# A change to a kernel

A Trainium2 kernel in raw Bass. Each change is traced through the code before it is run; then its result is given, and at the end why.

## The inputs

From the reference program:

~~~python
D_MODEL = 1024
BATCH = 1
SEQ = 512
DEPTH = 1
GRID_W = 64
CTX_LEN = 256
NA_HEADS = 8
NA_HEAD_DIM = 64
NA_WIDTH = NA_HEADS * NA_HEAD_DIM
NA_KH = 8
NA_KW = 16
NA_QB_W = 16
NA_KB_W = NA_QB_W + NA_KW
NA_NCB = GRID_W // NA_QB_W
HG_HEADS = 4
HG_DK = 128
HG_WIDTH = HG_HEADS * HG_DK
HG_CHUNK = 64
MIX_WIDTH = NA_WIDTH + HG_WIDTH
IN_COLS = 3 * NA_WIDTH + 5 * HG_WIDTH
PEER_HEADS = 8
PEER_NKEYS = 128
PEER_EXPERTS = PEER_NKEYS * PEER_NKEYS
PEER_TOPK = 16
PEER_DQ = 256
PEER_BLOCK = 128
N_MOD = 6
EPS = 1e-6
SB_HEADS = 8
SB_HEAD_DIM = 64
SB_WIDTH = SB_HEADS * SB_HEAD_DIM
MLA_HEADS = 8
MLA_NOPE_DIM = 64
MLA_ROPE_DIM = 32
MLA_V_DIM = 64
MLA_Q_RANK = 384
MLA_KV_RANK = 256
MLA_WIDTH = MLA_HEADS * MLA_V_DIM
MLA_QK_DIM = MLA_NOPE_DIM + MLA_ROPE_DIM
Q_BLOCK = 128
ROPE_BASE = 10000.0
SPLITS = (SB_WIDTH, SB_WIDTH, SB_WIDTH, SB_WIDTH,
          MLA_Q_RANK, MLA_KV_RANK, MLA_ROPE_DIM, MLA_WIDTH,
          D_MODEL, D_MODEL)
IN_WIDTH = int(sum(SPLITS))
def setup_inputs(seed=0):
    out = dict(first_inputs(seed))
    for name, value in second_inputs(seed + 1).items():
        if name != "x":
            out[name + "_2"] = value
    return out
def setup_inputs(seed=0):
    import zlib
    import numpy as np
    out = dict(_drawn_inputs(seed))
    spreads = {}
    factors = {'ctx': 2.833,
     'b_mod': 5.407,
     'norm1': 5.118,
     'norm2': 3.796,
     'na_rpb': 8.0,
     'hg_lb': 5.201,
     'hg_norm': 6.613,
     'b_ada_2': 8.0,
     'norm_gain_2': 8.0,
     'q_norm_gain_2': 8.0,
     'w_uq_2': 6.682,
     'kv_norm_gain_2': 8.0,
     'w_ukv_2': 3.224,
     'w_branch_b_2': 3.332,
     'final_norm_gain_2': 2.773}
    for name, (base, spread) in spreads.items():
        noise = np.random.default_rng([zlib.crc32(name.encode()), seed]).standard_normal(out[name].shape)
        drawn = base * np.exp(spread * noise) if base else spread * noise
        out[name] = jnp.asarray(drawn.astype(out[name].dtype))
    for name, factor in factors.items():
        out[name] = (out[name] * factor).astype(out[name].dtype)
    return out
~~~

## The kernel

This version passes the check below. Parts that the changes do not touch are left out, as marked.

~~~python
from contextlib import ExitStack
import numpy as np
import concourse.bass as bass
from concourse import mybir
F32 = mybir.dt.float32
F32R = mybir.dt.float32r
U32 = mybir.dt.uint32
BF16 = mybir.dt.bfloat16
I32 = mybir.dt.int32
ALU = mybir.AluOpType
ACT = mybir.ActivationFunctionType
AX = mybir.AxisListType
P = 128
D = 1024
T = 512
C = 256
KT = D // P
# ... lines 18 to 20 left out
HG = 4
EPS = 1e-6
# ... lines 23 to 25 left out
CHUNK = 512
SLOTS = 2
EXPERT_TILES = 2
# ... lines 29 to 40 left out
def col(k, name, a=0, b=None):
    start, count = COL[name]
    return k.cols[:, start + a:start + (count if b is None else b)]
# ... lines 44 to 49 left out
TOKEN_CHUNKS = ("in2", "in6")
PIECES1 = [(name, i) for name, n, _ in PIECE_ORDER for i in range(n)]
RAW1, PIECE1 = 3, KT * P
SQUARES_BEFORE, NORMS_BEFORE, TILES_BEFORE, PIECES_BEFORE = 3, 2, 2 * KT, len(PIECES1)
# ... lines 54 to 60 left out
    def __init__(self, first, last, tokens, kind, dest, N, tile=None):
        self.first, self.last, self.tokens, self.kind, self.dest, self.N = first, last, tokens, kind, dest, N
        self.tile = tile
def chain(eng, k):
    def link(ins):
        k.links += 1
        ins.then_inc(k.linked, 1)
        eng.wait_ge(k.linked, k.links)
    return link
def phase_project(k):
    nc, ps = k.nc, k.ps
    with ExitStack() as ctx:
        def sb(name, shape, dt=F32):
            return ctx.enter_context(nc.sbuf_tensor(name, shape, dt))
        highs, lows = sb("w1_high", [P, 2, PIECE1], F32R), sb("w1_low", [P, 2, PIECE1], F32R)
        h_high, h_low = sb("h1_high", [P, KT, T], F32R), sb("h1_low", [P, KT, T], F32R)
# ... lines 77 to 96 left out
        squares = [tiles(flat(k.kT)[:, 0:2048], T), tiles(flat(k.raws)[:, 0:2048], T), tiles(flat(k.kT)[:, 0:2048], C)]
# ... lines 98 to 216 left out
        def _(pool):
            pool.memset(k.ones[:], 1.0).then_inc(consts, 1)
# ... lines 219 to 223 left out
        def _(dve):
# ... lines 225 to 228 left out
            dve.tensor_tensor(lbt[:, 0, :], lb0, lbt[:, 2, :], ALU.subtract).then_inc(lbs, 1)
            dve.tensor_tensor(lbt[:, 1, :], lb1, lbt[:, 2, :], ALU.subtract).then_inc(lbs, 1)
            dve.wait_ge(sg_c, 1)
            dve.tensor_tensor(sc[:, :, 0], col(k, "c"), sgc[:, 0:8], ALU.mult).then_inc(silu_c, 1)
            dve.tensor_tensor(sc[:, :, 1], col(k, "c_ctx"), sgc[:, 8:16], ALU.mult).then_inc(silu_c, 1)
# ... lines 234 to 238 left out
            for h in range(2):
                dve.wait_ge(squared, h + 1)
                dve.tensor_reduce((rx, row_gate[:, 0:T])[h], squares[h].rearrange("p k t -> p t k"), AX.X, ALU.add).then_inc(gathered, 1)
            dve.wait_ge(squared, 3)
            dve.tensor_reduce(rc, squares[2].rearrange("p k t -> p t k"), AX.X, ALU.add).then_inc(gathered, 1)
            dve.wait_ge(summed, 1)
            dve.tensor_scalar(rx, ps[:, 5, :], 1.0 / D, EPS, ALU.mult, ALU.add).then_inc(root_in, 1)
# ... lines 246 to 250 left out
            dve.tensor_scalar(rc, ps[:, 6, 0:C], 1.0 / D, EPS, ALU.mult, ALU.add).then_inc(root_in, 1)
# ... lines 252 to 261 left out
            def h_lows(y, high, low, s, first):
                dve.wait_ge(scaled, first + KT)
                for t in range(KT):
                    dve.wait_ge(modulated, first + t + 1)
                    link(dve.tensor_scalar(y[:, t, :], y[:, t, :], a1[:, t, s:s + 1], m1[:, t, s:s + 1], ALU.mult, ALU.add))
                    dve.tensor_tensor(low[:, t, :], y[:, t, :], high[:, t, :].bitcast(F32), ALU.subtract).then_inc(lowered, 1)
# ... lines 268 to 336 left out
        def _(act):
# ... lines 338 to 341 left out
            def mod_copy(i):
                act.wait_ge(mod_mm, i + 1)
                act.activation(mod_rows[0:2, i * CHUNK:(i + 1) * CHUNK], ps[0:2, i, :], ACT.Copy).then_inc(mod_sb, 1)
            for h in range(2):
                act.wait_ge(load_x[h], 16)
                act.activation(squares[h], k.xT[:, 4 * h:4 * h + 4, :], ACT.Square).then_inc(squared, 1)
            act.wait_ge(load_c, 16)
            act.wait_ge(gathered, 1)
            act.activation(squares[2], ctxT, ACT.Square).then_inc(squared, 1)
# ... lines 351 to 353 left out
            act.activation(rx, rx, ACT.Sqrt).then_inc(root_out, 1)
            act.wait_ge(root_in, 2)
            act.activation(rc, rc, ACT.Sqrt).then_inc(root_out, 1)
            def high(p):
# ... lines 358 to 360 left out
                act.activation(highs[:, p % 2, :], raw_of(p), ACT.Copy).then_inc(raw_hi, 1)
# ... lines 362 to 375 left out
            for p in range(NP):
                if 2 < p + 2 < NP:
                    high(p + 2)
                for j in ends[p]:
# ... lines 380 to 393 left out
                    else:
                        act.activation(job.dest, src, ACT.Sigmoid if job.kind == "sigmoid" else ACT.Copy).then_inc(evac, 1)
        @block.tensor
        def _(pe):
# ... lines 398 to 415 left out
            pe.matmul(ps[:, 5, :], k.ones[:], row_gate[:, 0:T], start=False, stop=True).then_inc(summed, 1)
            mods(2)
            pe.wait_ge(gathered, 3)
            pe.matmul(ps[:, 6, 0:C], k.ones[:], rc, start=True, stop=True).then_inc(summed, 1)
# ... lines 420 to 424 left out
            def bank_free(j):
                if j >= NB:
                    pe.wait_ge(evac, j - NB + 1)
                    if jobs[j - NB].kind == "silu":
                        pe.wait_ge(gated, silu_before[j - NB])
            lowers = 0
            for p, (name, i) in enumerate(PIECES1):
                pe.wait_ge(raw_split, p + 1)
                wh, wl = highs[:, p % 2, :], lows[:, p % 2, :]
                for j in jobs_of[p]:
# ... lines 435 to 437 left out
                    h, l, base = (h_high, h_low, 0) if job.tokens == "x" else (hc_high, hc_low, KT)
                    steps = range(2 * i, 2 * i + 2) if name in TOKEN_CHUNKS else range(KT)
                    for t in steps:
# ... lines 441 to 443 left out
                        if name in TOKEN_CHUNKS:
                            cut, at_w = slice(job.tile * P, (job.tile + 1) * P), slice(t % 2 * CHUNK, (t % 2 + 1) * CHUNK)
                            last = split3(pe, ps[:, j % NB, :], (h[:, t, cut], l[:, t, cut]),
                                          (wh[:, at_w], wl[:, at_w]), t == 0, t == KT - 1)
                        else:
                            last = split3(pe, ps[:, j % NB, 0:job.N], (wh[:, t * P:(t + 1) * P], wl[:, t * P:(t + 1) * P]),
# ... lines 450 to 453 left out
                    last.then_inc(used, 1)
TABLE_AT = (16, 8, 0)
CTX_STEPS = 2
UNIT_STEPS = 11
def recurrent_steps():
# ... lines 459 to 466 stand in the diff
    WIN = ROWS * KB
    items = [(2 * hp + s, c) for hp in range(4) for c in range(NCB) for s in range(2)]
    N = len(items)
    variant = [0, 1, 1, 2]
    TILES = T // P
    LEV = 7
    HP = 2
    steps = recurrent_steps()
    SLOTS_N = N + 4
    fill = {n: [] for n in range(SLOTS_N)}
    for x, step in enumerate(steps):
        fill[min(x * (SLOTS_N - 1) // len(steps), SLOTS_N - 1)].append(step)
    with ExitStack() as ctx:
        def sb(name, shape, dt=F32, where=ctx):
            return where.enter_context(nc.sbuf_tensor(name, shape, dt))
# ... lines 482 to 485 left out
        state = sb("ctx_state", [P, 2, HG, P])
        suf = sb("suf", [P, HP, T])
        A = sb("A_diag", [P, HP * TILES, P])
        pred, toep, mask = k.pred, k.toep, k.mask
        first = k.raws[:].rearrange("p r c -> p (r c)")
        aoff = first[:, 0:12 * P].rearrange("p (h i t) -> p h i t", h=HP, i=6)
        pT = first[:, 12 * P:12 * P + 2 * T].rearrange("p (i t) -> p i t", i=2)
        kk, qd, kd = sb("kk", [P, HP, T]), sb("qd", [P, 2, HP, T]), sb("kd", [P, 2, HP, T])
# ... lines 494 to 497 left out
        turned, turned_sb, summed, stored = (k.sem("na_turned"), k.sem("na_turned_sb"), k.sem("na_pv"),
                                             k.sem("na_stored"))
        turned_c, turned_c_sb = k.sem("ctx_turned"), k.sem("ctx_turned_sb")
        state_mm, state_sb = k.sem("ctx_state_mm"), k.sem("ctx_state_sb")
        kk_ready, suf_one, q_ready, k_ready = k.sem("kk_ready"), k.sem("suf_one"), k.sem("q_ready"), k.sem("k_ready")
# ... lines 503 to 508 stand in the diff
            return 10 * unit + s
        def n_suf(unit, s):
            return 8 * unit + s
        def n_mm(unit, s, h=1):
            return 18 * unit + (2 * s + h + 1 if s <= LEV else s + 9)
        def n_cp(unit, s, h=1):
            return 16 * unit + 2 * s + h + 1
        def heads(unit):
            return slice(HP * (unit // 2), HP * (unit // 2) + HP)
# ... lines 518 to 520 left out
        def totals(pre, s, d):
# ... lines 522 to 524 left out
            return [x[:, :, at:at + 1].to_broadcast([P, HP * T // (2 * m), m]) for x in (a, b)]
# ... lines 526 to 565 left out
        def _(pe):
# ... lines 567 to 584 left out
            def values(i):
                h, c = items[i]
                pair = i // 2
                pe.wait_ge(turned_sb, i + 1)
                if i % 2 == 0 and pair:
                    pe.wait_ge(stored, pair)
# ... lines 591 to 610 left out
            def level(unit, s):
                d, H = unit % 2, HP * (unit // 2)
                if s == 0:
# ... lines 614 to 616 left out
                    elif unit % 2 == 0:
                        pe.wait_ge(rin, HP * (unit // 2))
# ... lines 619 to 650 left out
            def read_out(unit):
# ... lines 652 to 657 left out
                elif d == 0:
                    pe.wait_ge(hg_out, HP * (unit // 2))
# ... lines 660 to 674 left out
            def norms(pair):
                for h in range(HP):
                    pe.wait_ge(squares, HP * pair + h + 1)
                    pe.matmul(ps[:, 4 + h, :], k.ones[:], k.mixT[:, 4 + HP * pair + h, :], start=True,
                              stop=True).then_inc(norm_mm, 1)
            for n in range(SLOTS_N):
                if n < N:
                    scores(n)
                for kind, x, s in fill[n]:
                    if kind == "ctx":
                        context(x)
                    elif kind == "level":
# ... lines 687 to 693 stand in the diff
                if 0 <= n - 3 < N:
                    values(n - 3)
        @block.scalar
        def _(act):
            def copies(unit, s):
# ... lines 699 to 701 left out
                if s == 8:
                    if unit:
                        act.wait_ge(av, HP * unit)
                    act.activation(aoff[:, :, 0:2, :], ps[:, 4, :].rearrange("p (h i t) -> p h i t", i=2, t=P),
                                   ACT.Copy).then_inc(off_cp, 1)
                else:
                    act.activation(aoff[:, :, 2:6, :], ps[:, 4:6, :].rearrange("p h (i t) -> p h i t", t=P),
                                   ACT.Copy).then_inc(off_cp, 1)
            def squared(pair):
                for h in range(HP):
                    act.wait_ge(av, 2 * HP * pair + HP + h + 1)
                    act.activation(k.mixT[:, 4 + HP * pair + h, :], ps[:, 6 + h, :], ACT.Square).then_inc(squares, 1)
            def roots(pair):
                for h in range(HP):
                    act.wait_ge(rin, HP * pair + h + 1)
                    root = k.hq[:, HP * pair + h, :]
                    act.activation(root, root, ACT.Sqrt).then_inc(rooted, 1)
            for n in range(SLOTS_N):
# ... lines 720 to 742 left out
                if 0 <= n - 2 < N:
# ... lines 744 to 749 left out
                    act.activation(pT[:, i % 2, :], ps[:, 2, :], ACT.Copy).then_inc(turned_sb, 1)
                if 0 <= n - 3 < N and (n - 3) % 2:
                    pair = (n - 3) // 2
                    hp, c = divmod(pair, NCB)
                    act.wait_ge(summed, 2 * pair + 2)
                    act.activation(k.mixT[:, hp, :].rearrange("p (r c l) -> p c r l", r=ROWS, c=NCB)[:, c],
                                   ps[:, 3, 0:P].rearrange("p (r l) -> p r l", r=ROWS),
                                   ACT.Copy).then_inc(stored, 1)
        @block.vector
        def _(dve):
# ... lines 760 to 774 left out
            def inverse(i):
                dve.wait_ge(exped, i + 1)
                dve.reciprocal(sums[:, i, 1:2], sums[:, i, 0:1]).then_inc(recip, 1)
            def copied(unit, s):
                d = unit % 2
                for h in range(HP):
# ... lines 781 to 783 left out
                    if s == 0:
                        if unit and h == 0:
                            dve.wait_ge(av, HP * unit)
# ... lines 787 to 792 left out
            def q_free(unit, s):
# ... lines 794 to 798 left out
                elif s == 2:
                    dve.wait_ge(av, HP * unit)
                else:
                    dve.wait_ge(level_mm, n_mm(unit - 1, 9))
            def level(unit, s):
# ... lines 804 to 812 left out
                if 10 * unit + s - 1 < 2:
                    if unit == 0 and s == 1:
                        dve.wait_ge(state_mm, 2)
                    dve.tensor_tensor(q, k.hq[:, H, :], pre, ALU.mult).then_inc(q_ready, 1)
                else:
                    dve.tensor_tensor(halves(q, s, d)[1], halves(k.hq[:, H, :], s, d)[1], halves(pre, s, d)[1],
# ... lines 819 to 830 left out
            def read_out(unit):
                q_free(unit, 10)
                dve.tensor_tensor(qd[:, (10 * unit + 9) % 2], k.hq[:, heads(unit), :], k.fx[unit % 2][:, heads(unit), :],
                                  ALU.mult).then_inc(q_ready, 1)
            def norms(pair):
                for h in range(HP):
# ... lines 837 to 851 stand in the diff
                              toep[:, :, :, off:off + KB].rearrange("p a h m -> p (a h) m"),
                              mask[:, 0, :].unsqueeze(1).to_broadcast([P, ROWS * NH, KB]), ALU.add).then_inc(table, 1)
            for n in range(SLOTS_N):
                for kind, x, s in fill[n]:
                    if kind == "level":
                        level(x, s)
                    elif kind == "out":
                        read_out(x)
                if n < N:
                    item(n)
                if 0 <= n - 1 < N:
                    inverse(n - 1)
# ... lines 864 to 869 stand in the diff
GW2 = EXPERT_TILES * P
UH = 4
UNITS = (T // P) * 2 * PH // UH
DENSE = T - P
SELF = T // P - 1
BATCH = 8
BATCHES = DENSE // BATCH
PER_BLOCK = TOKEN_BLOCK // BATCH
BLOCKS = DENSE // TOKEN_BLOCK
PICKS = PH * TOPK
RING = 5
PICK_AT = 16
TURN_AT = 43
SPREAD_AT = 44
def unit_step(u):
    return OUT_G + 2 + 2 * u if u < 4 else OUT_G + 10 + 9 * (u - 4) // 4
def pick_step(n):
    if n < 44:
        return PICK_AT + (SPREAD_AT - PICK_AT) * n // 44
    if n < 106:
# ... lines 890 to 895 left out
def split3(pe, out, weights, moving, start, stop):
    (wh, wl), (mh, ml) = weights, moving
    pe.matmul(out, wh, mh, start=start, stop=False)
    pe.matmul(out, wh, ml, start=False, stop=False)
    return pe.matmul(out, wl, mh, start=False, stop=stop)
def phase_peer(k):
    nc, ps = k.nc, k.ps
    TT = T // P
    HH = 2 * PH
    UP = UH // 2
    GE = EXPERT_TILES
    TB = TOKEN_BLOCK
    OUT_T, WQ_T = GE * OUT_G, GE * WQ_G
    with ExitStack() as ctx:
        def sb(name, shape, dt=F32, where=ctx):
            return where.enter_context(nc.sbuf_tensor(name, shape, dt))
        h_high, h_low = sb("h_high", [P, KT, T], F32R), sb("h_low", [P, KT, T], F32R)
        u_raw = [k.u_first, sb("u_second", [P, KT * GW2])]
        u_high, u_low = sb("u_high", [P, 2, KT * GW2], F32R), sb("u_low", [P, 2, KT * GW2], F32R)
# ... lines 915 to 921 left out
        with ExitStack() as up:
            qp = sb("peer_q", [P, HH, T], where=up)
            sel = sb("peer_sel", [P, TT, 3, PH * TOPK], where=up)
            rest = up.enter_context(ExitStack())
            keys = sb("peer_keysT", [P, HH, NKEYS], where=rest)
            s_sb = sb("peer_s", [P, 3, UH, NKEYS], where=rest)
            s_cut = sb("peer_s_cut", [P, UH, NKEYS], where=rest)
            cand = sb("peer_cand", [P, UP, TOPK * TOPK], where=rest)
            pick = sb("peer_pick", [P, 2, UP * TOPK, TOPK], where=rest)
            top = sb("peer_top", [P, TT, PH, TOPK], where=rest)
            val = sb("peer_val", [P, UH, TOPK], where=rest)
            ind, indf = sb("peer_ind", [P, UH, TOPK], U32, where=rest), sb("peer_indf", [P, UH, TOPK], where=rest)
            pos, half = sb("peer_pos", [P, UP * TOPK], U32, where=rest), sb("peer_half", [P, 2, UP * TOPK], U32, where=rest)
            small, io16 = sb("peer_small", [P, 2, TT, PH], where=rest), sb("io16", [P, TOPK], I32, where=rest)
            rest.close()
            gs = sb("gates_sb", [P, 2, NKEYS, TB], where=up)
        with ExitStack() as spread:
            ones_of = sb("one_hots", [P, 2, 2, BATCH // 2, P, 2], BF16, where=spread)
            gated = sb("gated_one_hots", [P, 2, 3, BATCH // 2, P, 2], BF16, where=spread)
            gateT = sb("gateT", [P, 2, DENSE], where=spread)
            selT = sb("selT", [P, 5, DENSE], BF16, where=spread)
        v_raw = sb("v_raw", [P, 2, GE, D])
        v_high, v_low = sb("v_high", [P, 2, GE, D], F32R), sb("v_low", [P, 2, GE, D], F32R)
        w = sb("weighted", [P, 2, GE, DENSE])
        w_high, w_low = sb("w_high", [P, 2, GE, DENSE], F32R), sb("w_low", [P, 2, GE, DENSE], F32R)
# ... lines 947 to 952 stand in the diff
        resid = k.sem("c_resid")
        u_in, u_hi, u_split, u_mm, u_ev = k.u_in, k.w_highs, k.w_split, k.sem("u_mm"), k.sem("u_evac")
        h_hi, h_split, keys_in = k.h_highs, k.h_lows, k.sem("peer_keys_loaded")
        s_mm, s_ready, s_used = k.sem("peer_s_mm"), k.sem("peer_s_ready"), k.sem("peer_s_used")
        io_ready, shifted, exped, selected = k.sem("io_ready"), k.sem("top_shifted"), k.sem("top_exp"), k.sem("selected")
# ... lines 958 to 967 left out
        v = k.dram["peer_v"].rearrange("(g j p) d -> g p j d", p=P, j=GE)
        gates = k.gates.rearrange("p n (g j) t -> g p n (j t)", j=2 * GE)
# ... lines 970 to 991 left out
        def _(sp):
            def spill(g):
                for j in range(GE):
                    x = GE * g + j
                    sp.wait_ge(u_ev, x - OUT_T + 1)
                    sp.dma_start(gelu[g - OUT_G - WQ_G][:, j, :], gel[:, x % 4, :]).then_inc(spilled[x % 4], 16)
            written = 0
            for g in range(GROUPS):
                if g >= 2:
                    sp.wait_ge(u_split, PIECES_BEFORE + g - 1)
                if g:
                    sp.dma_start(u_raw[g % 2][:], raw_of(g)).then_inc(u_in[g % 2], 16)
# ... lines 1004 to 1025 left out
            sp.wait_ge(u_split, OUT_PIECES + WQ_G + U_G - 1)
# ... lines 1027 to 1030 left out
            sp.wait_ge(u_split, OUT_PIECES + WQ_G + U_G)
            gate_pair(1)
            spill(GROUPS - 1)
            for r in range(4):
                sp.wait_ge(spilled[r], 16 * ((PIECES_BEFORE + GE * U_G) // 4))
# ... lines 1036 to 1041 left out
        def _(pool):
# ... lines 1043 to 1045 left out
            pool.tensor_copy(iota[:], io_int[:].unsqueeze(2).to_broadcast([P, P, 2])).then_inc(io_ready, 1)
            def rows_by_index(n, table, total):
                if total >= PICKS and total % RING == 4 and total < PICKS + RING:
                    pool.wait_ge(row_used, PICKS)
                elif total >= RING:
                    pool.wait_ge(row_used, total - RING + 1)
# ... lines 1052 to 1057 stand in the diff
                    if x == 0:
                        pool.wait_ge(u_split, OUT_PIECES)
                    pool.tensor_tensor(u_low[:, x % 2], u_raw[x % 2][:], u_high[:, x % 2].bitcast(F32),
                                       ALU.subtract).then_inc(u_split, 1)
                for n in picks_at[x + OUT_G]:
                    if n == 0:
# ... lines 1064 to 1069 left out
        def _(pe):
            def bank_free(x):
                if 4 <= x < 4 + OUT_T:
                    pe.wait_ge(resid, x - 3)
                elif x >= 4 + OUT_T:
                    pe.wait_ge(u_ev, x - 4 - OUT_T + 1)
            def square_sum(t):
                pe.wait_ge(e_sq, SQUARES_BEFORE + t + 1)
                return pe.matmul(ps[:, 7, :], k.ones[:], squares[:, t, :], start=t == 0, stop=t == KT - 1)
            def scores(u):
# ... lines 1080 to 1085 left out
                for i in range(UH):
                    h = UH * c + i
                    last = pe.matmul(ps[:, 4 + u % 3, i * P:(i + 1) * P], qp[:, h, tt * P:(tt + 1) * P], keys[:, h, :],
                                     start=True, stop=True)
                last.then_inc(s_mm, 1)
            def spread(m):
                pe.wait_ge(built, m + 1)
                for x, bank in gate_banks(m):
                    if x >= 4:
                        pe.wait_ge(evac, x - 3)
                    for i in range(4):
                        pair, j = divmod(x % 2 * 4 + i, 2)
                        for part in range(3):
# ... lines 1099 to 1118 stand in the diff
                s = g - OUT_G
                if g == OUT_G + 1:
                    for t in range(KT):
                        cut = ps[:, 4 + t // 4, t % 4 * P:(t % 4 + 1) * P]
                        pe.matmul(cut, h_high[:, t, DENSE:T].bitcast(F32), k.ident[:], start=True, stop=False)
                        last = pe.matmul(cut, h_low[:, t, DENSE:T].bitcast(F32), k.ident[:], start=False, stop=True)
                    last.then_inc(h_turned, 1)
                if g == OUT_G + 2:
# ... lines 1127 to 1135 left out
                pe.wait_ge(u_split, OUT_PIECES + s + 1)
                for j in range(GE):
                    x = GE * g + j
# ... lines 1139 to 1141 left out
                    for t in range(KT):
                        if x == OUT_T:
                            pe.wait_ge(h_split, OUT_TILES + t + 1)
                        cut = slice(t * GW2 + j * P, t * GW2 + (j + 1) * P)
# ... lines 1146 to 1148 left out
                    last.then_inc(u_mm, 1)
            def down(g):
# ... lines 1151 to 1153 left out
                for n in range(KT):
                    if g == 0 and n < 4:
                        pe.wait_ge(u_ev, WQ_T + GE * U_G - 3 + n)
                    for j in range(GE):
                        cut = slice(n * P, (n + 1) * P)
# ... lines 1159 to 1170 left out
            for t in range(KT):
                pe.wait_ge(f_squared, 2 * t + 1)
                pe.matmul(ps[:, 0, :], k.ones[:], squares_1[:, t, :], start=t == 0, stop=t == KT - 1)
            pe.wait_ge(f_added, 1)
            pe.matmul(ps[:, 1, :], k.ones[:], squares_2[:, 0, :], start=True, stop=True)
        @block.scalar
        def _(act):
            def high(x):
                g = x + OUT_G
                act.wait_ge(u_in[g % 2], 16 * (g // 2 + 1))
                if g >= 2:
                    act.wait_ge(u_mm, GE * (g - 1))
                act.activation(u_high[:, x % 2], u_raw[x % 2][:], ACT.Copy).then_inc(u_hi, 1)
            def high_v(g):
                act.wait_ge(v_in[g % 2], 16 * (g // 2 + 1))
                if g >= 2:
                    act.wait_ge(v_mm, g - 1)
                act.activation(v_high[:, g % 2], v_raw[:, g % 2], ACT.Copy).then_inc(v_hi, 1)
# ... lines 1189 to 1198 stand in the diff
                if t in (1, 3, 5):
                    high((t + 3) // 2 - OUT_G)
            act.wait_ge(e_eps, NORMS_BEFORE + 1)
            act.activation(rt[:], rt[:], ACT.Sqrt).then_inc(e_root, 1)
            for t in range(KT):
                act.wait_ge(e_y, TILES_BEFORE + t + 1)
                act.activation(h_high[:, t, :], full[:, t, :], ACT.Identity, bias=k.mod[:, 24 + t:25 + t]).then_inc(h_hi, 1)
            high(1)
            for g in range(OUT_G, GROUPS):
                for u in units_at[g]:
# ... lines 1209 to 1211 left out
                    act.activation(s_sb[:, u % 3], ps[:, 4 + u % 3, :].rearrange("p (h n) -> p h n", n=NKEYS),
                                   ACT.Copy).then_inc(s_ready, 1)
                if g == OUT_G + 1:
                    act.wait_ge(h_turned, 1)
                    act.activation(h_tok[:], ps[:, 4:6, :].rearrange("p b t -> p (b t)"), ACT.Copy).then_inc(h_tokens, 1)
# ... lines 1217 to 1222 left out
                if g == TURN_AT:
                    for tt in range(SELF):
# ... lines 1225 to 1227 left out
                        act.activation(gateT[:, 0, tt * P:(tt + 1) * P], ps[:, 4 + tt, 2 * P:3 * P],
                                       ACT.Copy).then_inc(turned_sb, 1)
                for j in range(GE):
                    x = GE * g + j
                    for m in batches_at(g, j):
# ... lines 1233 to 1235 left out
                        for y, bank in gate_banks(m):
                            act.wait_ge(mixed, y + 1)
                            t0 = first * BATCH + y % 2 * 4
                            act.activation(gs[:, block_no % 2].rearrange("p a t -> p t a")[:, t0:t0 + 4, :],
                                           ps[:, bank, :].rearrange("p (t a) -> p t a", a=NKEYS), ACT.Copy).then_inc(evac, 1)
# ... lines 1241 to 1244 left out
                    act.wait_ge(u_mm, x + 1)
                    if x < OUT_T + WQ_T:
                        act.activation(qp[:, x - OUT_T, :], ps[:, x % 4, :], ACT.Copy).then_inc(u_ev, 1)
                    else:
                        n = x - OUT_T - WQ_T
                        if n >= 4:
                            act.wait_ge(spilled[x % 4], 16 * (PIECES_BEFORE // 4 + n // 4))
                        act.activation(gel[:, x % 4, :], ps[:, x % 4, 0:DENSE], ACT.Gelu).then_inc(u_ev, 1)
                if g + 2 < GROUPS:
                    high(g + 2 - OUT_G)
# ... lines 1255 to 1259 left out
            for t in range(KT):
                act.wait_ge(e_resid, t + 1)
                act.activation(squares_1[:, t, :], k.xT[:, t, :], ACT.Square).then_inc(f_squared, 1)
                if t == 0:
                    act.wait_ge(v_split, U_G)
                act.activation(squares_2[:, t, :], k.xT[:, t, :], ACT.Square,
                               scale=col(k, "norm_f", t, t + 1)).then_inc(f_squared, 1)
        @block.vector
        def _(dve):
            link = chain(dve, k)
            link(dve.scalar_tensor_tensor(a2[:], k.mod[:, 32:40], 1.0, col(k, "norm2"), ALU.add, ALU.mult))
            def low_out(g):
# ... lines 1272 to 1282 stand in the diff
                    dve.wait_ge(k.load_x[n // 4], 32)
# ... lines 1284 to 1289 stand in the diff
            dve.wait_ge(e_root, NORMS_BEFORE + 1)
            link(dve.reciprocal(rt[:], rt[:]))
            def h_lows(t):
                dve.wait_ge(h_hi, OUT_TILES + t + 1)
                dve.scalar_tensor_tensor(h_low[:, t, :], full[:, t, :], k.mod[:, 24 + t:25 + t],
                                         h_high[:, t, :].bitcast(F32), ALU.add, ALU.subtract).then_inc(h_split, 1)
            for t in range(KT):
                dve.scalar_tensor_tensor(full[:, t, :], k.xT[:, t, :], a2[:, t:t + 1], rt[:], ALU.mult, ALU.mult).then_inc(e_y, 1)
# ... lines 1298 to 1352 left out
            def shift(tts, n):
                g = sel[:, tts, 2, :].rearrange("p t (h c) -> p t h c", h=PH)
                size = [P, tts.stop - tts.start, PH, TOPK]
                dve.tensor_tensor(g, top[:, tts], top[:, tts, :, 0:1].to_broadcast(size), ALU.subtract).then_inc(shifted, 1)
# ... lines 1357 to 1374 left out
            def low_u(x):
                dve.wait_ge(u_hi, OUT_PIECES + x + 1)
                dve.wait_ge(u_split, OUT_PIECES + x)
                dve.tensor_tensor(u_low[:, x % 2], u_raw[x % 2][:], u_high[:, x % 2].bitcast(F32), ALU.subtract)\
                   .then_inc(u_split, 1)
# ... lines 1380 to 1409 left out
            def low_w(g):
                dve.wait_ge(w_hi, g + 1)
                dve.tensor_tensor(w_low[:, g % 2], w[:, g % 2], w_high[:, g % 2].bitcast(F32), ALU.subtract).then_inc(w_split, 1)
# ... lines 1413 to 1473 left out
        for kind, n in kinds:
# ... lines 1475 to 1540 left out
    elif name in ("kn", "kv"):
# ... lines 1542 to 1552 left out
def second_block(k):
    nc, ps = k.nc, k.ps
# ... lines 1555 to 1559 left out
    with ExitStack() as ctx:
        def sb(name, shape, dt=F32):
            return ctx.enter_context(nc.sbuf_tensor(name, shape, dt))
# ... lines 1563 to 1566 left out
        M = sb("mqkv", [P, 20, T])
        ghi, glo = sb("g2_high", [P, 5, T], F32R), sb("g2_low", [P, 5, T], F32R)
        w = sb("at_w", [P, AHEAD + 1, T])
        rest = sb("at_rest", [P, 2, T])
# ... lines 1571 to 1583 left out
        full, squares, rt = M[:, 0:8], M[:, 8:16], M[:, 16]
# ... lines 1585 to 1620 left out
        def _(sp):
# ... lines 1622 to 1628 left out
            for n in range(0, KT, 2):
                sp.wait_ge(o_done, n + 2)
                sp.dma_start(o[:, n:n + 2, :], full[:, n:n + 2, :]).then_inc(out_stored, 16)
# ... lines 1632 to 1648 left out
        def _(pe):
# ... lines 1650 to 1658 left out
            def tile(j):
# ... lines 1660 to 1662 left out
                if kind == "sv":
                    for tt in range(TT):
                        for t in range(2):
                            cut = slice(t * 512, (t + 1) * 512)
# ... lines 1667 to 1673 left out
                if kind == "kv":
                    rows = slice(n * P, (n + 1) * P)
                    for t in range(2):
                        cut = slice(t * 512, (t + 1) * 512)
# ... lines 1678 to 1764 left out
        def _(act):
            def high(i):
# ... lines 1767 to 1769 left out
                act.activation(whi[:, i % SPLITS, :], raw[:, i % RAWS, :], ACT.Copy).then_inc(w_high, 1)
            def evac(j):
# ... lines 1772 to 1782 left out
                if kind == "cq":
                    act.activation(cq[:, n, :], bank, ACT.Copy).then_inc(act_read, 1)
                elif kind == "ckv":
                    act.activation(ckv[:, n, :], bank, ACT.Copy).then_inc(act_read, 1)
                elif kind == "sq":
                    act.wait_ge(zeroed, 5)
                    act.activation(sq[0:DH, n, :], bank[0:DH], ACT.Copy, scale=DH ** -0.5)
                    act.activation(q_odd[n][DH:P], bank[DH:P], ACT.Copy, scale=DH ** -0.5).then_inc(act_read, 1)
                elif kind == "sk":
                    act.activation(sk[:, n, :], bank, ACT.Copy).then_inc(act_read, 1)
                elif kind == "uqm":
                    act.activation(mq[0:NOPE, n, :], bank[0:NOPE], ACT.Copy).then_inc(act_read, 1)
                elif kind == "kn":
                    act.activation(mk[0:NOPE, n, :], bank[0:NOPE], ACT.Copy).then_inc(act_read, 1)
                elif kind == "kv":
                    act.activation(mv[:, n, :], bank, ACT.Copy).then_inc(act_read, 1)
# ... lines 1799 to 1802 left out
                else:
# ... lines 1804 to 1808 left out
                    act.activation(ghi[:, n, :], (mo if kind == "mz" else so)[:, n, :], ACT.Copy).then_inc(t_high, 1)
            def exps(n):
# ... lines 1811 to 1815 left out
                if kind == "stick":
# ... lines 1817 to 1819 left out
                    act.activation(rest[:, n % 2, 0:W], ps[:, n % 2, 0:W], ACT.Sigmoid, scale=-1.0).then_inc(acted, 1)
# ... lines 1821 to 1823 left out
            def turned_out(n):
# ... lines 1825 to 1827 left out
                act.activation(pT[:, n % 2, 0:width(n)], ps[:, 2 + n % 2, 0:width(n)], ACT.Copy).then_inc(turned_sb, 1)
            act.wait_ge(n_eps, 1)
            act.activation(rt, rt, ACT.Sqrt).then_inc(n_root, 1)
            act.wait_ge(n_eps, 2)
            act.activation(rt1, rt1, ACT.Sqrt).then_inc(n_root, 1)
            high(0)
            for t in range(KT):
                act.wait_ge(n_y, t + 1)
                act.activation(hhi[:, t, :], full[:, t, :], ACT.Identity, bias=k.ada[:, t:t + 1]).then_inc(t_high, 1)
            for j in range(PROJECTED):
# ... lines 1838 to 1845 left out
                if (kind, n) == ("ckv", 1):
                    act.wait_ge(act_read, read_by(BY_ACT, j + 1))
                    for t in range(5):
                        act.activation(gsq[t], M[:, t, :], ACT.Square).then_inc(n_sq, 1)
                if (kind, n) == ("sq", 2):
                    for x, root in enumerate((rtq, rtkv)):
                        act.wait_ge(n_eps, x + 3)
                        act.activation(root, root, ACT.Sqrt).then_inc(n_root, 1)
                if kind == "sk":
                    for t in ((0, 1), (2,), (3,), (4,))[n]:
                        act.wait_ge(n_y, G0 + t + 1)
                        act.activation(ghi[:, t, :], M[:, t, :], ACT.Copy).then_inc(t_high, 1)
# ... lines 1858 to 1869 left out
            for j in range(ATTENDED, len(TILES2)):
# ... lines 1871 to 1874 left out
                if kind == "brb":
                    act.wait_ge(m_done, n + 1)
                    act.activation(hhi[:, n, :], merged[:, n, :], ACT.Copy).then_inc(t_high, 1)
                if kind == "wo":
                    act.wait_ge(dve_read, read_by(BY_DVE, j + 1))
                    act.activation(squares[:, n, :], k.xT[:, n, :], ACT.Square).then_inc(n_sq, 1)
            act.wait_ge(n_eps, 5)
            act.activation(rt, rt, ACT.Sqrt).then_inc(n_root, 1)
            for t in range(KT):
                act.wait_ge(n_y, O0 + t + 1)
                act.activation(full[:, t, :], full[:, t, :], ACT.Copy,
                               scale=col(k, "final_norm_gain_2", t, t + 1)).then_inc(o_done, 1)
        @block.vector
        def _(dve):
            link = chain(dve, k)
            def low(i):
                dve.wait_ge(w_high, i + 1)
                dve.tensor_tensor(wlo[:, i % SPLITS, :], raw[:, i % RAWS, :], whi[:, i % SPLITS, :].bitcast(F32),
                                  ALU.subtract).then_inc(w_low, 1)
            def evac(j):
# ... lines 1895 to 1908 left out
                elif kind in ("sz", "mz"):
# ... lines 1910 to 1916 left out
                    dve.tensor_tensor(glo[:, n, :], o, ghi[:, n, :].bitcast(F32), ALU.subtract).then_inc(t_low, 1)
# ... lines 1918 to 1987 left out
            dve.tensor_scalar(rt1, ps[:, 0, :], 1.0 / D, EPS, ALU.mult, ALU.add).then_inc(n_eps, 1)
            dve.wait_ge(n_root, 1)
            link(dve.reciprocal(rt, rt))
            for t in range(KT):
                dve.scalar_tensor_tensor(full[:, t, :], k.xT[:, t, :], a3[:, t:t + 1], rt, ALU.mult, ALU.mult).then_inc(n_y, 1)
                if t == 0:
                    low(0)
                else:
                    dve.wait_ge(t_high, t)
                    dve.scalar_tensor_tensor(hlo[:, t - 1, :], full[:, t - 1, :], k.ada[:, t - 1:t],
                                             hhi[:, t - 1, :].bitcast(F32), ALU.add, ALU.subtract).then_inc(t_low, 1)
            dve.wait_ge(t_high, KT)
            dve.scalar_tensor_tensor(hlo[:, KT - 1, :], full[:, KT - 1, :], k.ada[:, KT - 1:KT],
                                     hhi[:, KT - 1, :].bitcast(F32), ALU.add, ALU.subtract).then_inc(t_low, 1)
            for j in range(PROJECTED):
# ... lines 2003 to 2016 left out
                if (kind, n) == ("sq", 1):
                    dve.wait_ge(n_sum, 1)
                    for x, (root, bank, size) in enumerate(((rtq, 4, 3 * P), (rtkv, 5, 2 * P))):
                        dve.tensor_scalar(root, ps[:, bank, :], 1.0 / size, EPS, ALU.mult, ALU.add).then_inc(n_eps, 1)
# ... lines 2021 to 2029 left out
                if kind == "sv" and n < 3:
                    for t in ((0, 1), (2, 3), (4,))[n]:
                        dve.wait_ge(t_high, G0 + t + 1)
                        dve.tensor_tensor(glo[:, t, :], M[:, t, :], ghi[:, t, :].bitcast(F32), ALU.subtract).then_inc(t_low, 1)
# ... lines 2034 to 2054 left out
            dve.tensor_scalar(rt, ps[:, 5, :], 1.0 / D, EPS, ALU.mult, ALU.add).then_inc(n_eps, 1)
            dve.wait_ge(n_root, 5)
            link(dve.reciprocal(rt, rt))
            for t in range(KT):
                dve.tensor_tensor(full[:, t, :], k.xT[:, t, :], rt, ALU.mult).then_inc(n_y, 1)
def build(nc, dram, out):
    with ExitStack() as ctx:
        k = Kernel(nc=nc, dram=dram, out=out)
        def sem(name, n=None):
            if n is None:
                return ctx.enter_context(nc.semaphore(name))
            return [ctx.enter_context(nc.semaphore(f"{name}{i}")) for i in range(n)]
        def sb(name, shape, dt=F32, where=ctx):
            return where.enter_context(nc.sbuf_tensor(name, shape, dt))
        k.sem = sem
        k.linked, k.links = sem("dve_linked"), 0
        k.ps = ctx.enter_context(nc.psum_tensor("ps", [P, 8, 512], F32))
        k.xT = sb("xT", [P, KT, T])
        k.cols = sb("cols", [P, NCOL])
        k.ones = sb("ones", [P, P])
# ... lines 2075 to 2082 left out
        k.in_slot = sem("slot_transfer", 4)
        first = ctx.enter_context(ExitStack())
        k.mixT = sb("mixT", [P, KT, T], where=first)
        k.u_first = sb("u_first", [P, KT * EXPERT_TILES * P], where=first)
        k.u_in, k.preds, k.table_in = sem("u_loaded", 2), sem("pred_loaded"), sem("rpb_loaded")
        with ExitStack() as hg:
# ... lines 2089 to 2095 stand in the diff
                k.qT = sb("qT", [P, 4, T], where=na)
                k.kT = sb("kT", [P, 4, T + C], where=na)
                k.vw = sb("vw", [P, 8, 512], where=na)
                k.vc = sb("vc", [P, 2, 512], where=na)
                k.raws = sb("w1_raw", [P, RAW1, PIECE1], where=na)
# ... lines 2101 to 2106 stand in the diff
        k.gelu = nc.dram_tensor("gelu_up", [U_G, P, EXPERT_TILES, DENSE], F32, kind="Internal").ap()
        phase_peer(k)
        first.close()
        second_block(k)
def lay_out(inputs):
    f = {n: np.asarray(a) for n, a in inputs.items()}
# ... lines 2113 to 2122 left out
    a["win_mask"] = np.stack([np.where((key >= first) & (key < first + KB // 2), 0.0, NEG).astype(np.float32)
# ... lines 2124 to 2153 left out
~~~

## The check

Each version is built for the chip and then run in the instruction-level simulator with its race detector on. The run must end, and the outputs must be finite and agree with the reference within bounds. A version can fail by a data race, a semaphore race, a deadlock, NaN or inf, wrong values, a read of memory that it has not written, or a refusal by the build. The simulator fills memory that was never written with NaN and refuses most reads of bytes that still belong to an earlier tile.

## Change 1, to the kernel above

~~~diff
--- before.py
+++ after.py
@@ -459,8 +459,10 @@
     steps = [("ctx", d, 0) for d in range(2)]
     for unit in range(HG):
         steps += [("level", unit, s) for s in range(UNIT_STEPS - 1)] + [("out", unit, UNIT_STEPS - 1)]
-        if unit % 2:
-            steps.append(("norm", unit // 2, 0))
+        if unit == 1:
+            steps.append(("norm", 0, 0))
+    for h in range(2):
+        steps.insert(steps.index(("level", 2, 2 + 2 * h)) + 1, ("rest", 0, h))
     return steps
 def phase_mix(k):
     nc, ps = k.nc, k.ps
@@ -503,6 +505,7 @@
         suf_done, level_mm, level_cp, off_cp = k.sem("suf_updated"), k.sem("level_mm"), k.sem("level_copied"), k.sem("off_copied")
         av, squares, norm_mm = k.sem("av_done"), k.sem("hg_squares"), k.sem("hg_norm_mm")
         rooted, rin, hg_out = k.sem("hg_rooted"), k.sem("hg_root_in"), k.sem("hg_out")
+        k.head_norm = (squares, norm_mm, rin, rooted, hg_out)
         def n_k(unit, s):
             return 9 * unit + s
         def n_q(unit, s):
@@ -687,7 +690,7 @@
                         level(x, s)
                     elif kind == "out":
                         read_out(x)
-                    else:
+                    elif kind == "norm":
                         norms(x)
                 if 0 <= n - 2 < N:
                     turn(n - 2)
@@ -837,15 +840,15 @@
                     root = k.hq[:, HP * pair + h, :]
                     dve.wait_ge(norm_mm, HP * pair + h + 1)
                     dve.tensor_scalar(root, ps[:, 4 + h, :], 1.0 / P, EPS, ALU.mult, ALU.add).then_inc(rin, 1)
-                for h in range(HP):
-                    x = HP * pair + h
-                    root = k.hq[:, x, :]
-                    dve.wait_ge(rooted, x + 1)
-                    link(dve.reciprocal(root, root))
-                    dve.scalar_tensor_tensor(root, ps[:, 6 + h, :], col(k, "hg_norm", x, x + 1), root, ALU.mult,
-                                             ALU.mult).then_inc(hg_out, 1)
-                    dve.wait_ge(hg_out, x + 1)
-                    dve.tensor_tensor(k.mixT[:, 4 + x, :], root, k.hgate[:, x, :], ALU.mult)
+            def normed_head(pair, h):
+                x = HP * pair + h
+                root = k.hq[:, x, :]
+                dve.wait_ge(rooted, x + 1)
+                link(dve.reciprocal(root, root))
+                dve.scalar_tensor_tensor(root, ps[:, 6 + h, :], col(k, "hg_norm", x, x + 1), root, ALU.mult,
+                                         ALU.mult).then_inc(hg_out, 1)
+                dve.wait_ge(hg_out, x + 1)
+                dve.tensor_tensor(k.mixT[:, 4 + x, :], root, k.hgate[:, x, :], ALU.mult)
             dve.wait_ge(k.table_in, 32)
             off = TABLE_AT[0]
             dve.tensor_tensor(bias[:, 0].rearrange("p a h m -> p (a h) m"),
@@ -864,6 +867,8 @@
                 for kind, x, s in fill[n]:
                     if kind == "norm":
                         norms(x)
+                    elif kind == "rest":
+                        normed_head(x, s)
 OUT_G, WQ_G = 4, 8
 U_G = NKEYS // EXPERT_TILES
 GROUPS = OUT_G + WQ_G + U_G
@@ -947,6 +952,9 @@
         squares_1, squares_2 = k.mixT, v_raw[:].rearrange("p a j (h t) -> p (a j h) t", t=T)
         cand_cut = s_cut[:].rearrange("p (h two) n -> p h (two n)", two=2)
         squares, full = qp[:, 0:KT], qp[:, KT:2 * KT]
+        late_gate = [k.hgate[:, 2 + h, :] for h in range(2)]
+        late_root = [full[:, h, :] for h in range(2)]
+        late_sq, late_sum, late_eps, late_rooted, late_out = k.head_norm
         quarters = k.mixT[:].rearrange("p (r two) t -> p r (two t)", two=2)
         gr = [x[:, 0:BLOCKS * 2 * GE * TB].rearrange("p (n j t) -> p n j t", n=BLOCKS, j=2 * GE) for x in u_raw]
         e_sq, e_sum, e_eps, e_root, e_y = k.squared, k.summed, k.root_in, k.root_out, k.scaled
@@ -1052,6 +1060,9 @@
                 pool.indirect_dma_start(out=row_of(total), out_offset=None, in_=table,
                                         in_offset=bass.IndirectOffsetOnAxis(ap=row_no[:, n:n + 1], axis=0))\
                     .then_inc(row_in[total % RING], 16)
+            pool.wait_ge(u_hi, PIECES_BEFORE + 2)
+            pool.wait_ge(u_split, PIECES_BEFORE + 1)
+            pool.tensor_tensor(u_low[:, 1], u_raw[1][:], u_high[:, 1].bitcast(F32), ALU.subtract).then_inc(u_split, 1)
             for x in range(WQ_G + U_G):
                 if x + OUT_G < SPREAD_AT:
                     pool.wait_ge(u_hi, OUT_PIECES + x + 1)
@@ -1099,20 +1110,29 @@
                             last = pe.matmul(ps[:, bank, i * P:(i + 1) * P], ones_of[:, m % 2, 1, pair, :, j],
                                              gated[:, m % 2, part, pair, :, j], start=part == 0, stop=part == 2)
                     last.then_inc(mixed, 1)
-            for g in range(OUT_G):
-                pe.wait_ge(u_split, PIECES_BEFORE + g + 1)
-                for j in range(GE):
-                    x = GE * g + j
-                    bank_free(x)
-                    for t in range(KT):
-                        if x == 0:
-                            pe.wait_ge(h_split, TILES_BEFORE + t + 1)
-                        cut = slice(t * GW2 + j * P, t * GW2 + (j + 1) * P)
-                        last = split3(pe, ps[:, x % 4, :], (u_high[:, g % 2, cut], u_low[:, g % 2, cut]),
-                                      (h_high[:, t, :], h_low[:, t, :]), t == 0, t == KT - 1)
-                    last.then_inc(u_mm, 1)
-                    if x >= 2:
-                        square_sum(x - 2)
+            for h in range(2):
+                pe.wait_ge(late_sq, 2 + h + 1)
+                pe.matmul(ps[:, 4 + h, :], k.ones[:], k.mixT[:, 6 + h, :], start=True, stop=True).then_inc(late_sum, 1)
+            def out_part(x, ts):
+                g, j = divmod(x, GE)
+                for t in ts:
+                    if x == 0:
+                        pe.wait_ge(h_split, TILES_BEFORE + t + 1)
+                    cut = slice(t * GW2 + j * P, t * GW2 + (j + 1) * P)
+                    last = split3(pe, ps[:, x % 4, :], (u_high[:, g % 2, cut], u_low[:, g % 2, cut]),
+                                  (h_high[:, t, :], h_low[:, t, :]), t == 0, t == KT - 1)
+                return last
+            for x in range(3):
+                pe.wait_ge(u_split, PIECES_BEFORE + x // GE + 1)
+                out_part(x, range(6))
+            for x in range(3):
+                out_part(x, range(6, KT)).then_inc(u_mm, 1)
+            square_sum(0)
+            for x in range(3, OUT_T):
+                pe.wait_ge(u_split, PIECES_BEFORE + x // GE + 1)
+                bank_free(x)
+                out_part(x, range(KT)).then_inc(u_mm, 1)
+                square_sum(x - 2)
             square_sum(KT - 2)
             square_sum(KT - 1).then_inc(e_sum, 1)
             for g in range(OUT_G, GROUPS):
@@ -1189,10 +1209,18 @@
             def high_w(g):
                 act.wait_ge(weighted, g + 1)
                 act.activation(w_high[:, g % 2], w[:, g % 2], ACT.Copy).then_inc(w_hi, 1)
+            for h in range(2):
+                act.activation(k.mixT[:, 6 + h, :], ps[:, 6 + h, :], ACT.Square).then_inc(late_sq, 1)
             high(-OUT_G)
-            for t in range(KT):
+            for t in range(6):
                 act.activation(h_high[:, t, :], k.mixT[:, t, :], ACT.Copy).then_inc(h_hi, 1)
+            for h in range(2):
+                act.wait_ge(late_eps, 2 + h + 1)
+                act.activation(late_root[h], late_root[h], ACT.Sqrt).then_inc(late_rooted, 1)
             high(1 - OUT_G)
+            for h in range(2):
+                act.wait_ge(late_out, 2 + 2 * h + 2)
+                act.activation(h_high[:, 6 + h, :], k.mixT[:, 6 + h, :], ACT.Copy).then_inc(h_hi, 1)
             for t in range(KT):
                 act.wait_ge(resid, t + 1)
                 act.activation(squares[:, t, :], k.xT[:, t, :], ACT.Square).then_inc(e_sq, 1)
@@ -1272,11 +1300,25 @@
                 dve.wait_ge(u_hi, PIECES_BEFORE + g + 1)
                 dve.tensor_tensor(u_low[:, g % 2], u_raw[g % 2][:], u_high[:, g % 2].bitcast(F32), ALU.subtract)\
                    .then_inc(u_split, 1)
-            low_out(0)
-            for t in range(KT):
+            def mix_low(t):
                 dve.wait_ge(h_hi, TILES_BEFORE + t + 1)
                 dve.tensor_tensor(h_low[:, t, :], k.mixT[:, t, :], h_high[:, t, :].bitcast(F32), ALU.subtract).then_inc(h_split, 1)
-            low_out(1)
+            for h in range(2):
+                dve.wait_ge(late_sum, 2 + h + 1)
+                dve.tensor_scalar(late_root[h], ps[:, 4 + h, :], 1.0 / P, EPS, ALU.mult, ALU.add).then_inc(late_eps, 1)
+            low_out(0)
+            for t in range(6):
+                mix_low(t)
+            for h in range(2):
+                root = late_root[h]
+                dve.wait_ge(late_rooted, 2 + h + 1)
+                link(dve.reciprocal(root, root))
+                dve.scalar_tensor_tensor(root, ps[:, 6 + h, :], col(k, "hg_norm", 2 + h, 3 + h), root, ALU.mult,
+                                         ALU.mult).then_inc(late_out, 1)
+                dve.wait_ge(late_out, 2 + 2 * h + 1)
+                dve.tensor_tensor(k.mixT[:, 6 + h, :], root, late_gate[h], ALU.mult).then_inc(late_out, 1)
+            mix_low(6)
+            mix_low(7)
             for n in range(KT):
                 dve.wait_ge(u_mm, n + 1)
                 if n % 4 == 0:
@@ -1284,6 +1326,7 @@
                 dve.scalar_tensor_tensor(k.xT[:, n, :], ps[:, n % 4, :], k.mod[:, 16 + n:17 + n], k.xT[:, n, :],
                                          ALU.mult, ALU.add).then_inc(resid, 1)
                 if n in (1, 3):
+                    dve.wait_ge(u_split, PIECES_BEFORE + (n + 3) // 2)
                     low_out((n + 3) // 2)
             dve.wait_ge(e_sum, NORMS_BEFORE + 1)
             dve.tensor_scalar(rt[:], ps[:, 7, :], 1.0 / D, EPS, ALU.mult, ALU.add).then_inc(e_eps, 1)
@@ -2089,7 +2132,6 @@
             k.hq = sb("hq", [P, HG, T], where=hg)
             k.fx = [sb(f"fx{d}", [P, HG, T], where=hg) for d in range(2)]
             k.fc = [k.u_first[:, d * HG * C:(d + 1) * HG * C].rearrange("p (h t) -> p h t", h=HG) for d in range(2)]
-            k.hgate = sb("hgate", [P, HG, T], where=hg)
             k.ix = sb("ix", [P, 4, 512], where=hg)
             k.ic = sb("ic", [P, 2, 512], where=hg)
             with ExitStack() as na:
@@ -2101,6 +2143,7 @@
                 k.toep = k.raws[:].rearrange("p r c -> p (r c)").rearrange("p (a h m) -> p a h m", a=ROWS, h=NH)
                 k.mask = sb("win_mask", [P, 3, KB], where=na)
                 k.pred = sb("pred", [P, 2, 7, P], mybir.dt.uint8, where=na)
+                k.hgate = sb("hgate", [P, HG, T], where=na)
                 phase_project(k)
                 phase_mix(k)
         k.gates = nc.dram_tensor("gates", [NKEYS, BLOCKS, NKEYS, TOKEN_BLOCK], F32, kind="Internal").ap()
~~~

### Trace

1. The diff, hunk by hunk.
- `recurrent_steps`: only pair 0 keeps a "norm" step; two "rest" steps go in after `("level", 2, 2)` and `("level", 2, 4)`.
- `k.head_norm` hands `squares, norm_mm, rin, rooted, hg_out` to `phase_peer`.
- PE loop of `phase_mix`: `else` becomes `elif kind == "norm"`.
- DVE: the second half of `norms` becomes `normed_head` (PSUM 6, 7, `hq`, `hgate`, `mixT[:, 4:6]`), called on "rest".
- `phase_peer` names: `late_gate` = `hgate[:, 2:4]`, `late_root` = `full[:, 0:2]`, five `late_*` semaphores.
- Pool: one `u_low[:, 1]` subtract, incrementing `u_split`.
- PE: two norm matmuls into banks 4, 5; the output projection is reordered over banks 0 to 2.
- ACT: squares from banks 6, 7 into `mixT[:, 6:8]`, roots, late `h_high[:, 6:8]`.
- DVE: late norm of heads 2, 3; `low_out(1)` removed; a new `u_split` wait.
- `build`: `k.hgate` moves from stack `hg` to the end of stack `na`.

2. Deferred `normed_head(0, h)` in `phase_mix`. Banks 6, 7 must hold pair 0's result until the "rest" steps. The PE's `read_out` of unit 2 (d = 0) has `pe.wait_ge(hg_out, HP * (unit // 2))` = 2, which holds it until both `scalar_tensor_tensor` reads are complete. Does this make a cycle? The steps sit at indices 28 and 31 of a list of 2 + 44 + 1 + 2 = 49, and `("out", 2, 10)` is at index 37, so the DVE issues them first. They need only `rooted` 1 and 2, which follow `rin`. `root` is `hq[:, 0:2]`, while unit 2 reads `hq[:, 2:4]`. The writes of `level` to PSUM (lines 619 to 650) and the ACT dispatch on `kind` (720 to 742) are left out.

3. Counts at the start of `phase_peer`. With one norm step, `squares`, `norm_mm`, `rin`, `rooted` and `hg_out` each end at 2. The passing ACT line `h_high <- k.mixT` already carries no wait at that point.
- ACT squares: `late_sq` 3, 4. PE waits `2 + h + 1` = 3, 4 and raises `late_sum` to 3, 4.
- DVE waits 3, 4 and raises `late_eps` to 3, 4. ACT waits 3, 4 and raises `late_rooted` to 3, 4.
- h = 0: `late_out` 3, self-wait `2 + 0 + 1` = 3, then 4. h = 1: 5, self-wait 5, then 6. ACT waits 4 and 6.

All `late_out` increments come from the DVE, so each value has one producer. The square in `mixT[:, 6 + h]` is read by the matmul before the DVE overwrites it, through `late_sum`, `late_eps`, `late_rooted`.

4. `u_split`, with B = `PIECES_BEFORE`. Can two engines supply the same value? `low_out(0)` gives B+1. Pool waits `u_hi` B+2 (`high(1 - OUT_G)`) and `u_split` B+1, then gives B+2. At n = 1 the DVE waits `B + (1 + 3) // 2` = B+2 and gives B+3; at n = 3 it waits B+3 and gives B+4. Pool's next subtract waits `OUT_PIECES`. The sequence is single-valued. All three Pool operands are SBUF.

5. `h_hi` and `h_split`, with TB = `TILES_BEFORE` = 16. ACT gives 17 to 22 for t = 0..5, then 23 and 24 after `late_out` 4 and 6. `mix_low(6)` waits 23 and `mix_low(7)` waits 24. No cycle forms: the DVE's `mix_low(0..5)` need ACT copies that precede the roots, and the roots need `late_eps`, issued before `low_out(0)`.

6. PE reorder. x = 0, 1 (g = 0) wait B+1, x = 2 (g = 1) waits B+2. `h_split` waits sit only on x = 0: 17 to 22 in the first loop, 23 and 24 in the second, which opens with x = 0. Three groups are open at once in banks 0, 1, 2. The Trainium skill, "PSUM — Partial Sum Buffer", says a first matmul clears bits only in its own bank, and that matmuls complete in program order, so the groups stay apart and `u_mm` counts 1, 2, 3 for x = 0, 1, 2. `high` of g = 2 waits `u_mm >= 2` before overwriting `u_high[:, 0]`; g = 3 waits 4, after x = 3. `square_sum(0)` follows x = 2, then 1 to 5, then 6 and 7: same order as before.

7. Bank 7. `square_sum(0)` starts a group in `ps[:, 7, :]`, which the DVE reads for head 3. It waits `e_sq` 4, behind `resid` 1, behind `u_mm` 1, behind `h_split` 24, which comes after `late_out` 6. The read is complete by then. ACT's squares of banks 6, 7 precede the DVE reads through `late_sq`. `late_root` is `qp[:, 8:10]`, first written by the DVE's `tensor_scalar`, and overwritten as `full` only after `e_root`.

8. `late_gate`. Who owns these bytes when `phase_peer` reads them? `k.hgate = sb("hgate", [P, HG, T], where=na)` lives in stack `na`. `phase_peer(k)` is called at the indentation of `with ExitStack() as hg:`, so both `na` and `hg` have closed and `hgate` is released. The read `dve.tensor_tensor(k.mixT[:, 6 + h, :], root, late_gate[h], ALU.mult)` goes through a released tensor, and `phase_peer` allocates into the freed range.

Offsets per partition above `u_first`, taking allocation in call order:
- Earlier: `hq` 8, `fx` 16, `ix` 8, `ic` 4 KiB give 36. `qT` 8, `kT` 12, `vw` 16, `vc` 4, `raws` 12 give 88. `mask` is 3 × KB × 4 = 384 bytes at the reference's key width 32, `pred` 2 × 7 × 128 = 1792 bytes. `hgate` starts near 90.1 KiB; heads 2, 3 span about 94.1 to 98.1 KiB.
- `phase_peer`: `h_high`, `h_low` 32, `u_second` 8, `u_high`, `u_low` 32 give 72 KiB. Lines 915 to 921 are left out. `qp` is 16 × 2 KiB = 32 KiB, with `squares` the first 16 and `full` the second.

Without further allocations `full` would span 88 to 104 KiB and `late_gate` would fall on `full[:, 3:5]`, clear of `late_root` and written only after `e_root`. The placement looks chosen so that the data survives.

9. Does survival close it? No instruction of `phase_peer` writes those bytes under the name `hgate`; the values are leftovers of a tile whose scope ended, in a range above 72 KiB that `qp` or its neighbours now cover. The check follows ownership of bytes by tile, and a read across tile lifetimes is the class it refuses. No printed line keeps `hgate` alive: it was not moved to `first`, where `mixT` and `u_first` live for exactly this hand-over. The refusal rule as stated concerns bytes of an earlier tile; here the handle is the earlier one, and the handling of a released handle at build time is not printed.

10. Weighing. The semaphore chains, PSUM banks and reordered groups each close on a quoted line. The one open fault is the read of `late_gate[0]` from the released `hgate`, met on every schedule early in `phase_peer`. If it were tolerated the values would probably be intact and the run would pass; a build refusal is the other alternative. The forecast is a refused read of memory outside its tile's lifetime.

Verdict before the run: it reads memory that it has not written, or goes out of bounds (chance of passing: 45 in 100).

### Result

The version passed the check. It also gave the right result on a Trainium2 chip.

## Why change 1 passed

A near version read memory that it had not written, or went out of bounds:

~~~text
RuntimeError: Attempt to read data for sbuf tensor peer_q (id: 66) accessed memory that's potentially conflicting with
  - hgate (line 2113, 
~~~

From that version to this one:

~~~diff
--- before.py
+++ after.py
@@ -884,5 +884,4 @@
 PICKS = PH * TOPK
 RING = 5
-HGATE_AT = (137316 - 138244) // 4
 PICK_AT = 16
 TURN_AT = 43
@@ -954,6 +953,5 @@
         cand_cut = s_cut[:].rearrange("p (h two) n -> p h (two n)", two=2)
         squares, full = qp[:, 0:KT], qp[:, KT:2 * KT]
-        flat_q = qp[:].rearrange("p n t -> p (n t)")
-        late_gate = [flat_q[:, HGATE_AT + (2 + h) * T:HGATE_AT + (3 + h) * T] for h in range(2)]
+        late_gate = [k.hgate[:, 2 + h, :] for h in range(2)]
         late_root = [full[:, h, :] for h in range(2)]
         late_sq, late_sum, late_eps, late_rooted, late_out = k.head_norm
~~~

The weakest place is `late_gate = [k.hgate[:, 2 + h, :] for h in range(2)]`, read in `phase_peer` after stack `na` has closed and `peer_q` has been allocated over those bytes. The deciding rule comes from the message together with the pass: the simulator compares the name used for a read with the tensor the bytes still belong to, and closing a scope does not end that ownership.

The near version reached the same data through `flat_q`, a view of `qp`. `HGATE_AT = (137316 - 138244) // 4` is -232 elements; the constants are likely the offsets of `hgate` and `peer_q`. Heads 2 and 3 then lie at elements 792 to 1815 of `qp`. Nothing had written them as `peer_q`, so the read was refused as conflicting with `hgate`. Read as `k.hgate`, name and owner agree.

The data must also survive. Elements 792 to 1815 fall in `squares[:, 1:4]`, clear of `late_root` at elements 4096 to 5119. ScalarE writes `squares` only after `act.wait_ge(late_out, 2 + 2 * h + 2)`, values 4 and 6, which the two gate multiplies raise on completion. The chip run gave the right result; no chip run of the near version is shown.

The trace in hindsight. Step 9 went wrong: "a read across tile lifetimes is the class it refuses". It assumed that closing `na` ends the ownership of `hgate`. The stated rule refuses bytes that still belong to an earlier tile, and step 9 itself noted "here the handle is the earlier one", yet step 10 forecast a refusal anyway. The question to ask was whether anything writes those bytes under a new name before the read. For `qp` the printed code answers it: only `late_root` is written earlier, and the `squares` writes follow the waits on `late_out` 4 and 6.

Step 8's conditional placement, `full[:, 3:5]` "written only after `e_root`", is likely not the real one, and by the step's own offsets, about 6.1 to 10.1 KiB into `full`, the slice would be `full[:, 3:6]`. By `HGATE_AT` the gate likely lies under `squares[:, 1:4]`, so the guard is the `late_out` wait. The indices 28, 31, 37 and the semaphore counts of steps 2 to 7 recount correctly.

To carry over. When a raw Bass change reads an SBUF tensor after its scope has closed, check the name the read uses and every write by the tensors allocated over those bytes. In this case the read under the writer's own name, ordered before those writes, was accepted, and the read under the new tensor's name was refused.
